# A change to a kernel

A Trainium2 kernel in raw Bass. Each change is traced through the code before it is run; then its result is given, and at the end why.

## The inputs

From the reference program:

~~~python
D_MODEL = 1024
BATCH = 1
SEQ = 256
DEPTH = 1
N_META = 16
D_SSD = D_MODEL
D_CONF = D_MODEL
D_MIX = D_SSD + D_CONF
SSD_HEADDIM = 64
SSD_HEADS = D_SSD // SSD_HEADDIM
SSD_GROUPS = 4
SSD_HPG = SSD_HEADS // SSD_GROUPS
SSD_STATE = 128
SSD_CONV = 4
SSD_CHUNK = 128
D_XBC = D_SSD + 2 * SSD_GROUPS * SSD_STATE
CONF_KERNEL = 31
D_IN = D_SSD + D_XBC + SSD_HEADS + 2 * D_CONF
PEER_HEADS = 8
PEER_NKEYS = 128
PEER_EXPERTS = PEER_NKEYS * PEER_NKEYS
PEER_DKEY = 256
PEER_TOPK = 16
PEER_BLOCK = 256
EPS = 1e-5
DEPTH_2 = 2
CHUNK = 64
Q_BLOCK = 128
N_MIXERS = 3
NEG_INF = -1e30
REL_BUCKETS = 32
REL_MAX_DIST = 128
REL_HEADS = 16
D_FF = 2816
A_HEADS = 8
A_HD = 64
A_VD = 2 * A_HD
B_HEADS = 16
B_Q_RANK = 256
B_KV_RANK = 256
B_VD = 64
IDX_HEADS = 8
IDX_DIM = 64
TOPK_MAX = 256
C_Q_HEADS = 16
C_KV_HEADS = 2
C_GROUP = C_Q_HEADS // C_KV_HEADS
C_HD = 64
WINDOW = 128
WINDOW_CHUNKS = -(-WINDOW // CHUNK)
C_BEHIND = WINDOW_CHUNKS * CHUNK
_drawn_inputs = setup_inputs
def setup_inputs(seed=0):
    out = dict(first_inputs(seed))
    for name, value in second_inputs(seed + 1).items():
        if name != "x":
            out[name + "_2"] = value
    return out
def setup_inputs(seed=0):
    import zlib
    import numpy as np
    out = dict(_drawn_inputs(seed))
    spreads = {}
    factors = {'ssd_D': 2.938, 'conf_ln_b': 2.92, 'b_q_norm_2': 8.0}
    for name, (base, spread) in spreads.items():
        noise = np.random.default_rng([zlib.crc32(name.encode()), seed]).standard_normal(out[name].shape)
        drawn = base * np.exp(spread * noise) if base else spread * noise
        out[name] = __import__('jax').numpy.asarray(drawn.astype(out[name].dtype))
    for name, factor in factors.items():
        out[name] = (out[name] * factor).astype(out[name].dtype)
    return out
~~~

## The kernel

This version passes the check below. Parts that the changes do not touch are left out, as marked.

~~~python
from contextlib import ExitStack
import numpy as np
import concourse.bass as bass
from concourse import mybir
F32 = mybir.dt.float32
F32R = mybir.dt.float32r
BF16 = mybir.dt.bfloat16
U32 = mybir.dt.uint32
ALU = mybir.AluOpType
ACT = mybir.ActivationFunctionType
AX = mybir.AxisListType.X
P = 128
D = 1024
KD = D // P
SEQ = 256
META = 16
T = META + SEQ
RING = 4
# ... lines 19 to 23 left out
EPS_1, EPS_2 = 1e-5, 1e-6
CONF_TAPS = 31
SSD_TAPS = 4
HEADS = 16
GROUPS = 4
# ... lines 29 to 51 left out
UNIT0, OUT0, UNITS, SPLIT0 = {}, {}, {}, {}
_u = _o = _v = 0
for _name, _units, _m, _outs, _nb in PHASES:
    UNIT0[_name], OUT0[_name], UNITS[_name], SPLIT0[_name] = _u, _o, _units, _v
# ... lines 56 to 97 left out
    half, exact = BUCKETS // 2, BUCKETS // 4
# ... lines 99 to 103 left out
def build(nc, a, out):
# ... lines 105 to 107 left out
    with ExitStack() as ctx:
        def sb(name, shape, dt=F32):
            return ctx.enter_context(nc.sbuf_tensor(name, shape, dt))
        def sem(name):
            return ctx.enter_context(nc.semaphore(name))
        with nc.sbuf_tensor("router", [P, KD * T], F32) as router:
            pass
        with nc.sbuf_tensor("hot_keys_2", [P, 2, 8, P], F32) as hot_b:
            pass
        h = sb("h", [P, KD, T])
        with nc.sbuf_tensor("high_digit", [P, P, 16], F32) as high_digit:
            with nc.sbuf_tensor("diff", [P, 2, 8, P], F32) as diff:
# ... lines 120 to 122 left out
        with nc.sbuf_tensor("hots", [P, KD * T], F32) as hots:
            pass
        with nc.sbuf_tensor("hid_parts", [P, 4, SEQ], F32R) as hid_parts:
            pass
        sq = sb("sq", [P, KD, T])
        rstd = sb("rstd", [P, T])
        std = sb("std", [P, T])
        with nc.sbuf_tensor("ring_lo", [P, RING, SLOT], F32R) as ring_lo:
# ... lines 131 to 138 left out
        ps = ctx.enter_context(nc.psum_tensor("ps", [P, 8, 512], F32))
        ident = con[:, CON["ident"]:CON["ident"] + P]
        def C(name, n=P):
            return con[:, CON[name]:CON[name] + n]
# ... lines 143 to 149 stand in the diff
            def __call__(self, *shape):
                n = int(np.prod(shape))
# ... lines 152 to 159 left out
        def bc(v, axis, n):
            shape = list(v.shape)
            shape.insert(axis, n)
            return v.unsqueeze(axis).broadcast_to(shape)
# ... lines 164 to 169 left out
        unit_done = sem("unit_done")
        acc_free = sem("acc_free")
# ... lines 172 to 179 left out
            def link(ins):
                count[0] += 1
                ins.then_inc(step, 1)
                eng.wait_ge(step, count[0])
# ... lines 184 to 192 left out
        slot_t = sb("slot_t", [P, 3, SEQ])
        onehot = slot_t[0:BUCKETS, :, :].rearrange("p a t -> p (a t)")[:, 0:REL]
        rel_w = slot_t[0:BUCKETS, :, :].rearrange("p a t -> p (a t)")[:, REL:REL + HEADS]
        with nc.sbuf_tensor("mixer_part", [P, P * SEQ - REL - 2 * KD * HEADS], F32):
            with nc.sbuf_tensor("w_dt_hi", [P, KD, HEADS], F32R) as w_dt_hi:
                with nc.sbuf_tensor("w_dt_lo", [P, KD, HEADS], F32R) as w_dt_lo:
                    pass
        with nc.sbuf_tensor("before", [P, GATED_AT], F32):
            with nc.sbuf_tensor("gated_hi", [P, FF_CHUNKS, T], F32R) as gated_hi:
                with nc.sbuf_tensor("gated_lo", [P, FF_CHUNKS, T], F32R) as gated_lo:
                    with nc.sbuf_tensor("o_hi", [P, KD, T], F32R) as o_hi:
                        with nc.sbuf_tensor("o_lo", [P, KD, T], F32R) as o_lo:
                            with nc.sbuf_tensor("w_heads_hi", [P, KD, 8], F32R) as w_heads_hi:
                                with nc.sbuf_tensor("w_heads_lo", [P, KD, 8], F32R) as w_heads_lo:
                                    pass
        big = sb("big", [P, P * SEQ])
        m1 = Carve(big, P * SEQ)
        glu = m1(KD, CONF_TAPS - 1 + T)
# ... lines 211 to 215 left out
        mix = m1(16, SEQ)
        y = mix[:, 0:KD, :]
        conf = mix[:, KD:2 * KD, :]
        w_dt = m1(KD, HEADS)
        dt_rows = m1(12, T)
        dt_tok = m1(3, 2 * HEADS)
        cum = m1(3, 3 * HEADS)
        dta_rows = m1(2, HEADS * P)
        xdt = m1(3, D)
        b_tok = m1(2, GROUPS * P)
        conv_at = m1.at
# ... lines 227 to 232 stand in the diff
        m1.at = gate_at
# ... lines 234 to 240 stand in the diff
        hid = big[:, :].rearrange("p (i t) -> p i t", t=SEQ)
# ... lines 242 to 246 left out
        SAFE = m2.at // SEQ // RING
# ... lines 248 to 256 left out
        hot_a = ht(2, 8, P)
# ... lines 258 to 260 left out
        bias = m3(HEADS, TILE_W)
# ... lines 262 to 299 left out
        assert m3.at <= GATED_AT + 2 * FF_CHUNKS * T
# ... lines 301 to 308 stand in the diff
        z_raw, y_norm = sem("z_raw"), sem("y_norm")
# ... lines 310 to 314 left out
        x_mm, ecs_done, dec_in, dec_done, m_done, cs_done, y_mm, y_done = [
            sem(n) for n in ("x_mm", "ecs_done", "dec_in", "dec_done", "m_done", "cs_done", "y_mm", "y_done")]
# ... lines 317 to 323 stand in the diff
            sem(n) for n in ("gate_in", "gate_exp", "route_done", "route_turned")]
# ... lines 325 to 332 stand in the diff
            sem(n) for n in ("rel_loaded", "u_mm", "u_copied", "u_spread", "mask_loaded", "bias_loaded", "bias_ready")]
# ... lines 334 to 355 left out
        def hid_sq(k):
            return glu[:, k, 0:SEQ]
# ... lines 358 to 438 left out
        def _(pe):
# ... lines 440 to 461 left out
            def normed(c0, c1=T):
                return lambda k: hw_hi[:, k, c0:c1], lambda k: hw_lo[:, k, c0:c1]
# ... lines 464 to 469 left out
            def summed_stats(norm, c0):
                pe.wait_ge(sq_sum, (KD - 1) * (SUMMED[norm] + 1))
                nc.tensor.matmul(ps[:, 4, c0:T], C("mean_d"), sq[:, 0, c0:T], start=True, stop=True).then_inc(stat_ready, 1)
            def bank_wait(name, i, banks):
                o = OUT0[name] + i
                pe.wait_ge(acc_free, o - banks + 1 if i >= banks else OUT0[name])
            def straight(name, i, parts, n, banks=4, normed_before=None):
# ... lines 477 to 493 stand in the diff
            def loop_3(name, parts, n, g0):
                u0, o0 = SPLIT0[name], OUT0[name]
                pe.wait_ge(acc_free, o0)
                with pe.Fori(0, UNITS[name] // 12) as it:
                    for s in range(12):
                        if s % 3 == 0:
                            pe.wait_ge(acc_free, it * 4 + (o0 + s // 3 - 3))
# ... lines 501 to 515 left out
                last = nc.tensor.matmul(ps[:, 4, 0:T], C("mean_d"), sq[:, 2 * k, :], start=k == 0, stop=k == KD // 2 - 1)
            last.then_inc(stat_ready, 1)
            def project_dt():
# ... lines 519 to 521 left out
                for k in range(KD):
                    nc.tensor.matmul(ps[0:HEADS, 4, 0:T], w_dt_hi[:, k, :], hw_hi[:, k, :], start=k == 0, stop=False)
                    nc.tensor.matmul(ps[0:HEADS, 4, 0:T], w_dt_hi[:, k, :], hw_lo[:, k, :], start=False, stop=False)
# ... lines 525 to 540 stand in the diff
                    nc.tensor.matmul(ps[0:n, 4, a0:a0 + HEADS], C("upper")[0:n, 0:n], r, start=True, stop=True)
                    nc.tensor.matmul(ps[0:n, 4, a0 + HEADS:a0 + 2 * HEADS], C("later")[0:n, 0:n], r, start=True, stop=True)
                    last = nc.tensor.matmul(ps[:, 4, a0 + 2 * HEADS:a0 + 3 * HEADS], C("ones")[0:n, :], r, start=True, stop=True)
# ... lines 544 to 624 left out
            for e in range(KD):
                if e < 3:
                    pe.wait_ge(glu_done, (13 + e) // 2 + 1)
                else:
                    pe.wait_ge(z_raw, e - 2)
                mixed("z", e, (16 + e) % 3, SEQ, normed(META))
# ... lines 631 to 642 stand in the diff
                    pe.wait_ge(slot_loaded[u % RING], (u // RING + 1) * 16)
                    if half and j >= 4:
                        pe.wait_ge(acc_free, OUT0["mix_out"] + j - 3)
                    for k in range(KD):
                        if j == 0:
                            pe.wait_ge(ready, k + 1)
                        last = nc.tensor.matmul(ps[:, (0, 1, 2, 5)[j % 4], (j // 4) * SEQ:(j // 4 + 1) * SEQ],
                                                ring[:, u % RING, k * P:(k + 1) * P], mix[:, KD * half + k, :],
                                                start=half == 0 and j < 4 and k == 0, stop=half == 1 and k == KD - 1,
# ... lines 652 to 664 stand in the diff
            last.then_inc(var_mm, 1)
            out_half(0, y_norm, (7,))
            out_half(1, mix_ready, range(KD))
            for e in range(16):
                straight("query", e, normed(META), SEQ, normed_before=None if e else 8 * NORM["peer"])
# ... lines 670 to 672 left out
            for t in range(2):
                for b in range(4):
                    i = 4 * t + b
                    pe.wait_ge(acc_free, OUT0["query"] + (16 if t else 4 * b + 4))
                    if i >= 2:
                        pe.wait_ge(s_done, i - 1)
                    for j in range(4):
                        last = nc.tensor.matmul(ps[:, 5 + i % 2, j * P:(j + 1) * P], q_t[:, 4 * b + j, t * P:(t + 1) * P],
# ... lines 681 to 705 stand in the diff
                b = s % PARTS
                pe.wait_ge(split_done, it * 4 + (SPLIT0["up"] + s + 1))
# ... lines 708 to 832 left out
            nc.tensor.matmul(ps[:, 2, 0:2], C("ones")[0:64, :], small[0:64, 0, 0:2], start=True, stop=True).then_inc(lam_mm, 1)
# ... lines 834 to 888 left out
                    last = nc.tensor.matmul(ps[:, 4, 0:T], C("mean_256"), sq[:, 2 * i + k, :], start=k == 0, stop=k == 1)
# ... lines 890 to 1020 left out
        def _(dve):
# ... lines 1022 to 1036 left out
            def low(name, c, it=0):
                part_low(V_, name, it, c)
# ... lines 1039 to 1092 left out
            def xbc_event(i):
# ... lines 1094 to 1098 left out
                for k in (2, 1, 0):
                    late = SSD_TAPS - 1 - k
                    ins = V_.scalar_tensor_tensor(acc[:, late:T], x[:, 0:T - late], V("ssd_w", i * 4 + k), acc[:, late:T],
# ... lines 1102 to 1120 left out
            dve.wait_ge(dt_funcs, 4)
            link(V_.tensor_tensor(R(5), R(5), R(7), ALU.mult))
            link(V_.tensor_tensor(R(5), R(5), R(6), ALU.add))
# ... lines 1124 to 1135 stand in the diff
                        relay(V_.tensor_scalar(sums[0], x, V("conf_w", j * CONF_TAPS), V("conf_b", j), ALU.mult, ALU.add))
                    elif k == 1:
                        relay(V_.tensor_scalar(sums[1], x, V("conf_w", j * CONF_TAPS + 1), None, ALU.mult))
                    else:
                        relay(V_.scalar_tensor_tensor(sums[k % 2], x, V("conf_w", j * CONF_TAPS + k), sums[k % 2],
                                                      ALU.mult, ALU.add), k == CONF_TAPS - 1)
# ... lines 1142 to 1148 stand in the diff
                if j == 0:
# ... lines 1150 to 1159 stand in the diff
            def copy_cum():
                dve.wait_ge(cum_exp, 2)
# ... lines 1162 to 1171 left out
            def keep_state(c):
                dve.wait_ge(state_mm, c + 1)
                for half in range(2):
                    dst = state[:, c, half * 512:(half + 1) * 512]
                    if c == 0:
                        ins = V_.tensor_copy(dst, ps[:, 5 + half, :])
                    else:
# ... lines 1179 to 1181 left out
                        ins = V_.tensor_tensor(dst, dst, ps[:, 5 + half, :], ALU.add)
                ins.then_inc(state_done, 1)
                dve.wait_ge(state_done, c + 1)
            def decay_in(i):
                c, g = 1 + i // 4, i % 4
                dve.wait_ge(x_mm, i + 1)
# ... lines 1188 to 1196 stand in the diff
                V_.tensor_tensor(dst, dst, bc(ps[:, (7, 3)[i % 2], 0:P], 1, 4), ALU.mult).then_inc(m_done, 1)
            def keep_y(i):
                c, g = 1 + i // 4, i % 4
                dve.wait_ge(y_mm, i + 1)
                for k in range(2):
                    j = 2 * g + k
                    ins = V_.scalar_tensor_tensor(y[:, j, (c - 1) * P:c * P], xbc[:, j, CHUNKS[c][0]:CHUNKS[c][0] + P],
# ... lines 1204 to 1212 left out
            for e in range(16):
                if e % 2:
                    gate_pair(e // 2)
                if 3 <= e < 6:
# ... lines 1217 to 1227 stand in the diff
                conv_taps(4)
            keep_y(7)
            dve.wait_ge(y_done, 8)
# ... lines 1231 to 1245 stand in the diff
            dve.wait_ge(cstd_done, 1)
            link(V_.reciprocal(rstd[:, 0:SEQ], std[:, 0:SEQ]))
            for k in range(KD):
                V_.tensor_tensor(conf[:, k, :], conf[:, k, :], rstd[:, 0:SEQ], ALU.mult).then_inc(ln_in, 1)
# ... lines 1250 to 1273 left out
                step(V_.tensor_tensor(pick, bc(place, 2, TOPK), bc(C("iota", TOPK), 1, TOPK), ALU.is_equal))
                step(V_.tensor_tensor(pick, pick, bc(table, 1, TOPK), ALU.mult))
                step(V_.tensor_reduce(dst, pick, AX, ALU.add))
            results, ahead = [0], [2]
# ... lines 1278 to 1307 left out
            link(V_.tensor_copy(low_u, exp_2))
# ... lines 1309 to 1373 stand in the diff
                V_.tensor_tensor(hid_parts[:, 2 + b, :], at(hid, it * 4 + c), hid_parts[:, b, :].bitcast(F32),
                                 ALU.subtract).then_inc(hid_split, 1)
# ... lines 1376 to 1646 left out
        def _(act):
# ... lines 1648 to 1678 left out
            R = lambda i: dt_rows[0:HEADS, i, :]
# ... lines 1680 to 1695 left out
            for e in range(4, 18):
# ... lines 1697 to 1699 left out
                if e == 15:
                    act.wait_ge(cum_mm, 1)
                    A_(cum[0:META, 0, HEADS:2 * HEADS], ps[0:META, 4, HEADS:2 * HEADS], ACT.Exp).then_inc(cum_exp, 1)
# ... lines 1703 to 1712 stand in the diff
                    A_(b_tok[0:n, e - 4, :], ps[0:n, 7, :], ACT.Copy).then_inc(btok_done, 1)
            def z_copy(e):
                act.wait_ge(unit_done, UNIT0["z"] + e + 1)
                A_(z[:, e, :], ps[:, (16 + e) % 3, 0:SEQ], ACT.Copy).then_inc(z_raw, 1)
            def row_exp(i):
                act.wait_ge(dec_in, i + 1)
# ... lines 1719 to 1722 left out
            for e in range(8):
                if e < 6:
# ... lines 1725 to 1740 stand in the diff
            act.wait_ge(var_mm, 1)
            A_(std[:, 0:SEQ], ps[:, 4, 0:SEQ], ACT.Sqrt, bias=eps[EPS_1]).then_inc(cstd_done, 1)
            for k in range(KD):
                act.wait_ge(ln_in, k + 1)
                A_(mix[:, KD + k, :], conf[:, k, :], ACT.Silu, bias=V("ln_b", k), scale=V("ln_g", k)).then_inc(mix_ready, 1)
            high("query", 0)
            high("query", 1)
# ... lines 1748 to 1753 left out
            for i in range(8):
# ... lines 1755 to 1769 stand in the diff
                        high("down", s + 2, it)
# ... lines 1771 to 1791 stand in the diff
            with act.Fori(0, UNITS["up"] // RING - 1) as it:
# ... lines 1793 to 1805 left out
            def ffn(f, c0):
                high(f"ffn{f}_in", 2)
                root(f"ffn{f}", c0, EPS_2)
                o0 = OUT0[f"ffn{f}_in"]
# ... lines 1810 to 1970 left out
            def b_exps(hd):
                act.wait_ge(b_soft_in, hd + 1)
                c = 8 * (hd % 2)
                for t, (a0, a1) in enumerate(((0, TILE_1), (TILE_1, TILE_W))):
                    s = soft_b[:, hd % 2, a0:a1]
                    ins = A_(s, s, ACT.Exp, bias=small_b[:, 0, c + 2 + t:c + 3 + t], accum_out=small_b[:, 0, c + 4 + t:c + 5 + t])
# ... lines 1977 to 1995 left out
            for j in range(KD):
# ... lines 1997 to 2000 left out
                act.wait_ge(acc_free, OUT0["b_out"] + j + 1)
                A_(sq[:, j, META:T], h[:, j, META:T], ACT.Square).then_inc(sq_ready, 1)
            ffn(4, META)
        @block.gpsimd
        def _(pool):
# ... lines 2006 to 2011 stand in the diff
                n = CHUNKS[c][1]
                pool.wait_ge(cum_exp, 2)
                pool.wait_ge(xdt_done, 2 * c + 2)
                nc.gpsimd.tensor_tensor(xdtd[0:n, c, :].rearrange("p (h d) -> p h d", d=64),
# ... lines 2016 to 2023 stand in the diff
                if 1 <= i < 7:
# ... lines 2025 to 2027 left out
                    pool.wait_ge(y_mm, i - 1)
# ... lines 2029 to 2034 stand in the diff
                    pool.wait_ge(sq_ready, 8 * NORM[norm] + k + 1)
                    if k > 1:
# ... lines 2037 to 2050 stand in the diff
            nc.gpsimd.memset(head_mean[:, :], 0.0).then_inc(means_made, 1)
            pool.wait_ge(means_made, 1)
# ... lines 2053 to 2056 left out
            nc.gpsimd.tensor_copy(q_mean[:, HEADS - 1:HEADS], C("mean_256", 1))
# ... lines 2058 to 2095 left out
    keys = np.stack([f["peer_sub_keys_1"][0], f["peer_sub_keys_2"][0]], 1).reshape(16, KEYS, P)
# ... lines 2097 to 2138 left out
~~~

## The check

Each version is built for the chip and then run in the instruction-level simulator with its race detector on. The run must end, and the outputs must be finite and agree with the reference within bounds. A version can fail by a data race, a semaphore race, a deadlock, NaN or inf, wrong values, a read of memory that it has not written, or a refusal by the build. The simulator fills memory that was never written with NaN and refuses most reads of bytes that still belong to an earlier tile.

## Change 1, to the kernel above

~~~diff
--- before.py
+++ after.py
@@ -143,7 +143,6 @@
         def V(name, j=0, rows=P):
             return vec[0:rows, VEC[name] + j:VEC[name] + j + 1]
         eps = {EPS_1: con[:, CON["eps"]:CON["eps"] + 1], EPS_2: con[:, CON["eps"] + 1:CON["eps"] + 2]}
-        TURN_AT = 28
         class Carve:
             def __init__(self, base, size):
                 self.base, self.at, self.size = base, 0, size
@@ -227,6 +226,8 @@
         ecs, dec_l = m1(2, 512), m1(2, 512)
         gate_at = m1.at
         cs_c = m1(2, 512)
+        products = m1(2, 512)
+        group_mean = m1(1, 2 * GROUPS - 1)[:, 0, :]
         m1_end = m1.at
         m1.at = state_at
         state = m1(2, D)
@@ -234,7 +235,9 @@
         gate_std = m1(GROUPS, SEQ)
         m1.at = conv_at
         conv = m1(4, T)
-        gate_rstd = gate_std
+        tap_sums = slot_t[:, 0:2, :].rearrange("p a t -> p (a t)")
+        VECTOR_TILES, POOL_TILES = (0, 1, 2, 3, 6, 7), (4, 5)
+        POOL_STEPS = CONF_TAPS // 2 + 1
         xdtd = Carve(sq[:, :, :].rearrange("p k t -> p (k t)"), KD * T)(2, D)
         u_rows = big[0:HEADS, P * SEQ - REL:P * SEQ]
         assert m1_end <= P * SEQ - REL - 2 * KD * HEADS
@@ -301,8 +304,8 @@
         m3.at = GATED_AT + 2 * (FF_CHUNKS + KD) * T + 2 * KD * 8
         v_b = m3(3, D)
         wdt_loaded, pads_clear = sem("wdt_loaded"), sem("pads_clear")
-        dt_mm, dt_sums, dt_funcs, dt_done, dt_turned, dt_copied = [
-            sem(n) for n in ("dt_mm", "dt_sums", "dt_funcs", "dt_done", "dt_turned", "dt_copied")]
+        dt_mm, dt_sums, dt_funcs = [
+            sem(n) for n in ("dt_mm", "dt_sums", "dt_funcs")]
         sig_ready, glu_done = sem("sig_ready"), sem("glu_done")
         sq_pair, hw_scaled, hw_high, narrow_high, narrow_low = [
             sem(n) for n in ("sq_pair", "hw_scaled", "hw_high", "narrow_high", "narrow_low")]
@@ -317,7 +320,7 @@
         gated_y, gsq_done, gstat, gstd_done = sem("gated_y"), sem("gsq_done"), sem("gstat"), sem("gstd_done")
         mean_mm, centred, csq_done, var_mm, cstd_done, ln_in, mix_ready = [
             sem(n) for n in ("mean_mm", "centred", "csq_done", "var_mm", "cstd_done", "ln_in", "mix_ready")]
-        conf_done = sem("conf_done")
+        conf_done, tap_products, tap_added = sem("conf_done"), sem("tap_products"), sem("tap_added")
         keys_loaded, s_mm, s_done, xn_ready = [
             sem(n) for n in ("keys_loaded", "s_mm", "s_done", "xn_ready")]
         gate_in, gate_exp, route_done, route_turned = [
@@ -325,8 +328,8 @@
         y_tok_ready, y_tok_half = sem("y_tok_ready"), sem("y_tok_half")
         gates_mm, gated_hid, y_acc = sem("gates_mm"), sem("gated_hid"), sem("y_acc")
         slots_ready = sem("slots_ready")
-        hot_dve, hot_act, hot_diff, hot_abs = [
-            sem(n) for n in ("hot_dve", "hot_act", "hot_diff", "hot_abs")]
+        hot_dve, hot_act, hot_diff, hot_abs, low_digit = [
+            sem(n) for n in ("hot_dve", "hot_act", "hot_diff", "hot_abs", "low_digit")]
         meta_loaded = sem("meta_loaded")
         u_saved = sem("u_saved")
         rel_loaded, u_mm, u_copied, u_spread, mask_loaded, bias_loaded, bias_ready = [
@@ -477,17 +480,16 @@
                 bank_wait(name, i, banks)
                 u = UNIT0[name] + i
                 split(SPLIT0[name] + i + 1, u % RING, acc_bank(i % banks, n), *parts, normed_before=normed_before)
-            def loop_8(name, parts, n, norm=None, c0=0, first=0, last=None):
+            def loop_8(name, parts, n, norm=None, c0=0):
                 u0, o0 = SPLIT0[name], OUT0[name]
-                if not first:
-                    pe.wait_ge(acc_free, o0)
+                pe.wait_ge(acc_free, o0)
                 if norm:
                     for s in range(RING):
                         pe.wait_ge(acc_free, o0 + s - 3)
                         split(u0 + s + 1, s, acc_bank(s, n), *parts, normed_before=8 * (NORM[norm] - 1) if s == 0 else None)
                         if s == 0:
                             summed_stats(norm, c0)
-                with pe.Fori(1 if norm else first, last or UNITS[name] // RING) as it:
+                with pe.Fori(1 if norm else 0, UNITS[name] // RING) as it:
                     for s in range(RING):
                         pe.wait_ge(acc_free, it * 4 + (o0 + s - 3))
                         split(it * 4 + (u0 + s + 1), s, acc_bank(s, n), *parts)
@@ -525,16 +527,16 @@
                     last = nc.tensor.matmul(ps[0:HEADS, 4, 0:T], w_dt_lo[:, k, :], hw_hi[:, k, :], start=False, stop=k == KD - 1)
                 last.then_inc(dt_mm, 1)
             def turn_dt():
-                pe.wait_ge(dt_done, 1)
+                pe.wait_ge(dt_sums, 3)
                 pe.wait_ge(u_copied, 2)
                 for c, (t0, n) in enumerate(CHUNKS):
                     for i, row in enumerate((10, 11)):
                         at0 = (2 * c + i) * HEADS
                         last = nc.tensor.transpose(ps[0:n, 4, at0:at0 + HEADS], dt_rows[0:HEADS, row, t0:t0 + n],
                                                    ident[0:HEADS, 0:HEADS])
-                last.then_inc(dt_turned, 1)
+                last.then_inc(dt_mm, 1)
             def cumulate():
-                pe.wait_ge(dt_copied, 1)
+                pe.wait_ge(dt_sums, 4)
                 for c, (t0, n) in enumerate(CHUNKS):
                     r = dt_tok[0:n, c, HEADS:2 * HEADS]
                     a0 = c * 3 * HEADS
@@ -631,12 +633,24 @@
                 if e < 7:
                     decay_rows(e + 1)
                 mix_step(e)
+            def conf_mean(i):
+                if i < len(VECTOR_TILES):
+                    pe.wait_ge(conf_done, i + 1)
+                else:
+                    pe.wait_ge(tap_added, POOL_STEPS * (i - len(VECTOR_TILES) + 1))
+                return nc.tensor.matmul(ps[:, 3, 0:SEQ], C("mean_d"), conf[:, (VECTOR_TILES + POOL_TILES)[i], :],
+                                        start=i == 0, stop=i == KD - 1)
+            pe.wait_ge(pads_clear, 4)
+            for j in range(KD):
+                pe.wait_ge(gsq_done, j + 1)
+                g = j // 2
+                last = nc.tensor.matmul(ps[0:GROUPS, 6, 0:SEQ], group_mean[:, GROUPS - 1 - g:2 * GROUPS - 1 - g], sq[:, j, META:T],
+                                        start=j == 0, stop=j == KD - 1)
+            last.then_inc(gstat, 1)
+            pe.wait_ge(gstd_done, 2)
             for g in range(GROUPS):
-                pe.wait_ge(gsq_done, 2 * g + 2)
-                for k in range(2):
-                    last = nc.tensor.matmul(ps[:, 6 + g // 2, (g % 2) * 256:(g % 2) * 256 + 256], C("mean_256"),
-                                            sq[:, 2 * g + k, META:T], start=k == 0, stop=k == 1)
-                last.then_inc(gstat, 1)
+                nc.tensor.matmul(ps[:, 7 - g // 2, (g % 2) * SEQ:(g % 2 + 1) * SEQ], ident[0:GROUPS, g:g + 1].broadcast_to([GROUPS, P]),
+                                 gate_std[0:GROUPS, 0, :], start=True, stop=True).then_inc(gstat, 1)
             def out_half(half, ready, tiles):
                 for j in tiles:
                     u = UNIT0["mix_out"] + KD * half + j
@@ -652,13 +666,11 @@
                                                 skip_group_check=True)
                     last.then_inc(unit_done, 1)
             pe.wait_ge(z_raw, KD)
-            out_half(0, y_norm, range(6))
-            for k in range(KD):
-                if k == KD - 1:
-                    out_half(0, y_norm, (6,))
-                pe.wait_ge(conf_done, k + 1)
-                last = nc.tensor.matmul(ps[:, 3, 0:SEQ], C("mean_d"), conf[:, k, :], start=k == 0, stop=k == KD - 1)
+            out_half(0, y_norm, range(5))
+            for i in range(KD):
+                last = conf_mean(i)
             last.then_inc(mean_mm, 1)
+            out_half(0, y_norm, (5, 6))
             for k in range(KD):
                 pe.wait_ge(csq_done, k + 1)
                 last = nc.tensor.matmul(ps[:, 4, 0:SEQ], C("mean_d"), hid_sq(k), start=k == 0, stop=k == KD - 1)
@@ -681,25 +693,27 @@
                                                 keys_t[:, 4 * b + j, :], start=True, stop=True)
                     last.then_inc(s_mm, 1)
             pe.wait_ge(xn_ready, KD)
-            loop_8("down", normed(META), SEQ, last=TURN_AT)
+            loop_8("down", normed(META), SEQ)
             pe.wait_ge(route_done, 1)
             for i, v in enumerate((exp_1, exp_high, gate, exp_low)):
                 for t in range(2):
                     dst = ps[:, 4 + (2 * i + t) // 4, ((2 * i + t) % 4) * P:((2 * i + t) % 4 + 1) * P]
                     last = nc.tensor.transpose(dst, v[:, t, :], ident)
             last.then_inc(route_turned, 1)
-            loop_8("down", normed(META), SEQ, first=TURN_AT)
-            pe.wait_ge(acc_free, OUT0["up"])
-            for n in range(SEQ // 8):
-                b = n % 2
+            def gates(n, b, first):
                 pe.wait_ge(hot_dve, n + 1)
                 pe.wait_ge(hot_act, n + 1)
-                if n >= 2:
+                if not first:
                     pe.wait_ge(gated_hid, n - 1)
                 for i in range(8):
-                    last = nc.tensor.matmul(ps[:, 2 * b + i // 4, (i % 4) * P:(i % 4 + 1) * P], hot_b[:, b, i, :],
+                    last = nc.tensor.matmul(ps[:, 4 + 2 * b + i // 4, (i % 4) * P:(i % 4 + 1) * P], hot_b[:, b, i, :],
                                             hot_a[:, b, i, :], start=True, stop=True)
                 last.then_inc(gates_mm, 1)
+            gates(0, 0, True)
+            gates(1, 1, True)
+            with pe.Fori(1, SEQ // 16) as it:
+                gates(it * 2, 0, False)
+                gates(it * 2 + 1, 1, False)
             pe.wait_ge(acc_free, OUT0["ffn1_in"])
             pe.wait_ge(gated_hid, SEQ // 8)
             def up_unit(it, s, start, stop):
@@ -1124,12 +1138,13 @@
             link(V_.tensor_scalar(R(8), R(1), 0.0, None, ALU.max))
             link(V_.tensor_tensor(R(10), R(8), R(5), ALU.add))
             link(V_.tensor_scalar(R(8), R(10), dt_rows[0:HEADS, 9, 0:1], None, ALU.mult))
-            V_.tensor_scalar(R(11), R(8), -1.0, None, ALU.mult).then_inc(dt_done, 1)
+            V_.tensor_scalar(R(11), R(8), -1.0, None, ALU.mult).then_inc(dt_sums, 1)
             tap = [0]
             def conv_taps(n):
                 sums = (ps[:, 4, 0:SEQ], ps[:, 4, SEQ:2 * SEQ])
-                for at_tap in range(tap[0], min(tap[0] + n, KD * CONF_TAPS)):
-                    j, k = at_tap // CONF_TAPS, at_tap % CONF_TAPS
+                for at_tap in range(tap[0], min(tap[0] + n, len(VECTOR_TILES) * CONF_TAPS)):
+                    i, k = at_tap // CONF_TAPS, at_tap % CONF_TAPS
+                    j = VECTOR_TILES[i]
                     x = glu[:, j, META + k:META + k + SEQ]
                     if k == 0:
                         dve.wait_ge(glu_done, j + 1)
@@ -1142,7 +1157,7 @@
                     if k == CONF_TAPS - 1:
                         link(V_.tensor_copy(conf[:, j, :], sums[0]))
                         V_.tensor_tensor(conf[:, j, :], conf[:, j, :], sums[1], ALU.add).then_inc(conf_done, 1)
-                        dve.wait_ge(conf_done, j + 1)
+                        dve.wait_ge(conf_done, i + 1)
                 tap[0] += n
             def gate_pair(j):
                 dve.wait_ge(sig_ready, j + 1)
@@ -1150,10 +1165,10 @@
                     dve.wait_ge(pads_clear, 1)
                 V_.tensor_tensor(glu[:, j, CONF_TAPS - 1:], ps[:, 2 * j % 3, 0:T], sig[:, j % 2, :], ALU.mult).then_inc(glu_done, 1)
             def copy_dt():
-                dve.wait_ge(dt_turned, 1)
+                dve.wait_ge(dt_mm, 2)
                 V_.tensor_copy(dt_tok[0:META, 0, :], ps[0:META, 4, 0:2 * HEADS])
-                V_.tensor_copy(dt_tok[:, 1:3, :], ps[:, 4, 2 * HEADS:6 * HEADS].rearrange("p (c n) -> p c n", c=2)).then_inc(dt_copied, 1)
-                dve.wait_ge(dt_copied, 1)
+                V_.tensor_copy(dt_tok[:, 1:3, :], ps[:, 4, 2 * HEADS:6 * HEADS].rearrange("p (c n) -> p c n", c=2)).then_inc(dt_sums, 1)
+                dve.wait_ge(dt_sums, 4)
                 for c in range(2):
                     V_.tensor_copy(dta_rows[:, c, :].rearrange("p (h l) -> p h l", l=P),
                                    bc(dt_tok[:, 1 + c, HEADS:2 * HEADS], 2, P)).then_inc(dta_spread, 1)
@@ -1188,9 +1203,10 @@
                 dst = dec_l[:, i % 2, :].rearrange("p (r l) -> p r l", l=P)
                 if i >= 2:
                     dve.wait_ge(y_mm, i - 1)
-                link(V_.tensor_tensor(dst, ps[:, 5 + i % 2, :].rearrange("p (r l) -> p r l", l=P),
-                                      bc(cum[:, c, 4 * g:4 * g + 4], 2, P), ALU.add))
-                V_.tensor_tensor(dst, dst, bc(C("causal"), 1, 4), ALU.add).then_inc(dec_in, 1)
+                for r in range(4):
+                    ins = V_.scalar_tensor_tensor(dst[:, r, :], ps[:, 5 + i % 2, r * P:(r + 1) * P], cum[:, c, 4 * g + r:4 * g + r + 1],
+                                                  C("causal"), ALU.add, ALU.add)
+                ins.then_inc(dec_in, 1)
             def decay_out(i):
                 dve.wait_ge(dec_done, i + 1)
                 dst = dec_l[:, i % 2, :].rearrange("p (r l) -> p r l", l=P)
@@ -1217,11 +1233,11 @@
                     scale_x(e - 3)
                 if e in (9, 11):
                     keep_state((e - 9) // 2)
-                if e % 2:
-                    conv_taps(11 if e < 6 else 14)
+                if e % 2 and e < 15:
+                    conv_taps(14)
             for i in range(8):
                 decay_in(i)
-                conv_taps(3)
+                conv_taps(4)
                 if i >= 1:
                     keep_y(i - 1)
                 decay_out(i)
@@ -1231,15 +1247,15 @@
             for j in range(KD):
                 dve.wait_ge(z_ready, j + 1)
                 V_.tensor_tensor(y[:, j, :], y[:, j, :], z[:, j, :], ALU.mult).then_inc(gated_y, 1)
-            conv_taps(17)
-            for half in range(2):
-                dve.wait_ge(gstd_done, half + 1)
-                for g in (2 * half, 2 * half + 1):
-                    link(V_.reciprocal(gate_rstd[:, g, :], gate_std[:, g, :]))
-                    for j in (2 * g, 2 * g + 1):
-                        V_.scalar_tensor_tensor(mix[:, j, :], y[:, j, :], V("ssd_norm", j), gate_rstd[:, g, :],
-                                                ALU.mult, ALU.mult).then_inc(y_norm, 1)
-            conv_taps(KD * CONF_TAPS - tap[0])
+            conv_taps(6)
+            dve.wait_ge(gstd_done, 1)
+            V_.reciprocal(gate_std[0:GROUPS, 0, :], gate_std[0:GROUPS, 0, :]).then_inc(gstd_done, 1)
+            for j in range(KD):
+                g = j // 2
+                dve.wait_ge(gstat, g // 2 * 2 + 3)
+                V_.scalar_tensor_tensor(mix[:, j, :], y[:, j, :], V("ssd_norm", j), ps[:, 7 - g // 2, (g % 2) * SEQ:(g % 2 + 1) * SEQ],
+                                        ALU.mult, ALU.mult).then_inc(y_norm, 1)
+            conv_taps(len(VECTOR_TILES) * CONF_TAPS - tap[0])
             dve.wait_ge(mean_mm, 1)
             for k in range(KD):
                 V_.tensor_tensor(conf[:, k, :], conf[:, k, :], ps[:, 3, 0:SEQ], ALU.subtract).then_inc(centred, 1)
@@ -1309,65 +1325,57 @@
             link(V_.tensor_scalar(low_u, low_u, 7, None, ALU.bitwise_and))
             link(V_.tensor_copy(exp_low, low_u))
             link(V_.tensor_tensor(exp_high, exp_2, exp_low, ALU.subtract))
-            assert ahead[0] <= RING * TURN_AT - 2
-            while ahead[0] < RING * TURN_AT - 2:
+            while ahead[0] % RING != 2:
                 low("down", ahead[0])
                 ahead[0] += 1
+            with dve.Fori(ahead[0] // RING, UNITS["down"] // RING) as it:
+                for s in range(RING):
+                    low("down", s + 2, it)
             dve.wait_ge(gate_exp, 1)
             sums = gsum.rearrange("p t h -> p (t h)")
             link(V_.tensor_reduce(sums, g3, AX, ALU.add))
             link(V_.reciprocal(sums, sums))
             V_.tensor_tensor(g3, g3, bc(sums, 2, TOPK), ALU.mult).then_inc(route_done, 1)
-            for s in range(4):
-                low("down", RING * TURN_AT - 2 + s)
             dve.wait_ge(route_turned, 1)
             flat = slot_t.rearrange("p a t -> p (a t)")
-            low_keys = std[:, 0:SEQ]
             V_.tensor_copy(flat[:, 0:512], ps[:, 4, :])
-            V_.tensor_copy(flat[:, 512:768], ps[:, 5, 0:256])
-            V_.tensor_copy(low_keys, ps[:, 5, 256:512]).then_inc(slots_ready, 1)
+            V_.tensor_copy(flat[:, 512:768], ps[:, 5, 0:256]).then_inc(slots_ready, 1)
+            gate_low = ps[:, 0:4, :].rearrange("p b (t k) -> p (b t) k", k=8)
+            dve.wait_ge(acc_free, OUT0["up"])
+            link(V_.tensor_tensor(gate_low, bc(ps[:, 5, 256:512], 2, 8), bc(C("iota", 8), 1, SEQ), ALU.is_equal))
             dve.wait_ge(slots_ready, 1)
-            gate_low = ps[:, 4:8, :].rearrange("p b (t k) -> p (b t) k", k=8)
-            def low_digits(q):
-                toks = slice(64 * q, 64 * q + 64)
-                v = gate_low[:, toks, :]
-                link(V_.tensor_tensor(v, bc(low_keys[:, toks], 2, 8), bc(C("iota", 8), 1, 64), ALU.is_equal))
-                link(V_.tensor_tensor(v, v, bc(slot_t[:, 2, toks], 2, 8), ALU.mult))
-            for q in range(4):
-                low("down", RING * TURN_AT + 2 + q)
-                low_digits(q)
-            with dve.Fori(TURN_AT + 1, UNITS["down"] // RING) as it:
-                for s in range(RING):
-                    low("down", s + 2, it)
-            def high_digits(q):
-                at_tok = 64 * (q % 2)
-                link(V_.tensor_tensor(high_digit[:, at_tok:at_tok + 64, :], bc(slot_t[:, 1, 64 * q:64 * q + 64], 2, 16),
-                                      bc(C("iota_8", 16), 1, 64), ALU.is_equal))
-            def one_hots(n):
-                if n >= 2:
+            V_.tensor_tensor(gate_low, gate_low, bc(slot_t[:, 2, :], 2, 8), ALU.mult).then_inc(low_digit, 1)
+            dve.wait_ge(low_digit, 1)
+            def high_digits(tile):
+                link(V_.tensor_tensor(high_digit[:, :, :], bc(slot_t[:, 1, tile * P:(tile + 1) * P], 2, 16),
+                                      bc(C("iota_8", 16), 1, P), ALU.is_equal))
+            high_digits(0)
+            def one_hots(n, tile, at_tok, b):
+                if not (isinstance(n, int) and n < 2):
                     dve.wait_ge(gates_mm, n - 1)
-                at_tok = 8 * (n % 16)
-                V_.tensor_tensor(hot_b[:, n % 2, :, :].rearrange("p t (a k) -> p t a k", k=8),
-                                 bc(high_digit[:, at_tok:at_tok + 8, :], 3, 8), bc(gate_low[:, 8 * n:8 * n + 8, :], 2, 16),
+                at_g = at_tok + tile * P
+                high = high_digit[:, at_tok:at_tok + 8, :] if isinstance(n, int) else high_digit[:, bass.ds(at_tok, 8), :]
+                low_g = gate_low[:, at_g:at_g + 8, :] if isinstance(n, int) else gate_low[:, bass.ds(at_g, 8), :]
+                V_.tensor_tensor(hot_b[:, b, :, :].rearrange("p t (a k) -> p t a k", k=8), bc(high, 3, 8), bc(low_g, 2, 16),
                                  ALU.mult).then_inc(hot_dve, 1)
-            def gate_hidden(n):
+            def gate_hidden(n, tok, b):
                 dve.wait_ge(gates_mm, n + 1)
-                v = hid[:, :, 8 * n:8 * n + 8]
-                b = n % 2
-                V_.tensor_tensor(v, v, ps[:, 2 * b:2 * b + 2, :].rearrange("p c (t i) -> p i (c t)", i=P),
+                v = hid[:, :, tok:tok + 8] if isinstance(n, int) else hid[:, :, bass.ds(tok, 8)]
+                V_.tensor_tensor(v, v, ps[:, 4 + 2 * b:6 + 2 * b, :].rearrange("p c (t i) -> p i (c t)", i=P),
                                  ALU.mult).then_inc(gated_hid, 1)
-            dve.wait_ge(unit_done, UNIT0["up"])
-            high_digits(0)
-            one_hots(0)
-            one_hots(1)
-            high_digits(1)
-            for n in range(SEQ // 8):
-                gate_hidden(n)
-                if n in (8, 16):
-                    dve.wait_ge(hot_dve, n)
-                    high_digits(n // 8 + 1)
-                if n + 2 < SEQ // 8:
-                    one_hots(n + 2)
+            for tile in range(2):
+                n0 = tile * P // 8
+                if tile:
+                    high_digits(tile)
+                one_hots(n0, tile, 0, 0)
+                one_hots(n0 + 1, tile, 8, 1)
+                with dve.Fori(0, P // 16 - 1) as it:
+                    gate_hidden(it * 2 + n0, it * 16 + tile * P, 0)
+                    one_hots(it * 2 + (n0 + 2), tile, it * 16 + 16, 0)
+                    gate_hidden(it * 2 + (n0 + 1), it * 16 + (tile * P + 8), 1)
+                    one_hots(it * 2 + (n0 + 3), tile, it * 16 + 24, 1)
+                gate_hidden(n0 + P // 8 - 2, tile * P + P - 16, 0)
+                gate_hidden(n0 + P // 8 - 1, tile * P + P - 8, 1)
             def hidden_low(it, c):
                 dve.wait_ge(hid_hi_done, it * 4 + (c + 1))
                 b = c % PARTS
@@ -1703,10 +1711,34 @@
                     A_(cum[:, 1, HEADS:3 * HEADS], ps[:, 4, 4 * HEADS:6 * HEADS], ACT.Exp).then_inc(cum_exp, 1)
             xbc_silu(14)
             xbc_silu(15)
+            made = [0]
+            def tap_product(n):
+                for at_step in range(made[0], min(made[0] + n, len(POOL_TILES) * POOL_STEPS)):
+                    i, p = at_step // POOL_STEPS, at_step % POOL_STEPS
+                    j = POOL_TILES[i]
+                    if p == 0:
+                        act.wait_ge(glu_done, j + 1)
+                        if i == 0:
+                            act.wait_ge(pads_clear, 1)
+                        else:
+                            act.wait_ge(tap_added, POOL_STEPS * i)
+                    elif p >= 3:
+                        act.wait_ge(tap_added, POOL_STEPS * i + p - 2)
+                    for k in range(2 * p, min(2 * p + 2, CONF_TAPS)):
+                        dst = (products[:, p % 2, :] if p else tap_sums)[:, (k % 2) * SEQ:(k % 2 + 1) * SEQ]
+                        x, w = glu[:, j, META + k:META + k + SEQ], V("conf_w", j * CONF_TAPS + k)
+                        if k == 0:
+                            ins = A_(dst, x, ACT.Identity, bias=V("conf_b", j), scale=w)
+                        else:
+                            ins = A_(dst, x, ACT.Copy, scale=w)
+                    ins.then_inc(tap_products, 1)
+                made[0] += n
             for e in range(16):
                 high("conf", e + 2)
                 if e % 2:
                     conf_sigmoid(e // 2)
+                if e >= 10:
+                    tap_product(1)
                 if 4 <= e < 6:
                     n = CHUNKS[e - 4][1]
                     act.wait_ge(turned, 3 * (e - 4) + 3)
@@ -1725,16 +1757,21 @@
                     high("z", e + 2)
                 row_exp(e)
                 z_copy(e)
+                tap_product(2)
             act.wait_ge(z_raw, KD)
+            def gated_square(j):
+                act.wait_ge(gated_y, j + 1)
+                A_(sq[:, j, META:T], y[:, j, :], ACT.Square).then_inc(gsq_done, 1)
             for e in range(8):
                 A_(z[:, e, :], z[:, e, :], ACT.Silu).then_inc(z_ready, 1)
-            for j in range(KD):
-                act.wait_ge(gated_y, j + 1)
-                A_(sq[:, j, META:T], y[:, j, :], ACT.Square).then_inc(gsq_done, 1)
-            act.wait_ge(gstat, 2)
-            A_(gate_std[:, 0:2, :].rearrange("p g t -> p (g t)"), ps[:, 6, :], ACT.Sqrt, bias=eps[EPS_1]).then_inc(gstd_done, 1)
-            act.wait_ge(gstat, 4)
-            A_(gate_std[:, 2:4, :].rearrange("p g t -> p (g t)"), ps[:, 7, :], ACT.Sqrt, bias=eps[EPS_1]).then_inc(gstd_done, 1)
+                if e >= 3:
+                    gated_square(e - 3)
+            A_(std[:, 0:1], eps[EPS_1], ACT.Sqrt)
+            for j in range(5, KD):
+                gated_square(j)
+            act.wait_ge(gstat, 1)
+            A_(gate_std[0:GROUPS, 0, :], ps[0:GROUPS, 6, 0:SEQ], ACT.Sqrt, bias=eps[EPS_1][0:GROUPS]).then_inc(gstd_done, 1)
+            tap_product(len(POOL_TILES) * POOL_STEPS - made[0])
             for k in range(KD):
                 act.wait_ge(centred, k + 1)
                 A_(hid_sq(k), conf[:, k, :], ACT.Square).then_inc(csq_done, 1)
@@ -1755,15 +1792,6 @@
                 t, b = i // 4, i % 4
                 act.wait_ge(s_mm, i + 1)
                 A_(scores[:, t, 4 * b:4 * b + 4, :].rearrange("p j k -> p (j k)"), ps[:, 5 + i % 2, :], ACT.Copy).then_inc(s_done, 1)
-            def hots_act(n):
-                b = n % 2
-                rows = hot_a[:, b, :, :].rearrange("p i k -> p (i k)")
-                act.wait_ge(hot_diff, n + 1)
-                if n >= 2:
-                    act.wait_ge(gates_mm, n - 1)
-                A_(rows, diff[:, b, :, :].rearrange("p i k -> p (i k)") if n >= 2 else rows, ACT.Abs).then_inc(hot_abs, 1)
-                act.wait_ge(hot_abs, n + 1)
-                A_(rows, rows, ACT.Relu, bias=C("ones", 1), scale=-1.0).then_inc(hot_act, 1)
             def hidden(first, last):
                 with act.Fori(first, last) as it:
                     for s in range(RING):
@@ -1771,21 +1799,30 @@
                         act.wait_ge(unit_done, it * RING + (UNIT0["down"] + s + 1))
                         A_(at(hid, it * RING + s), ps[:, s, 0:SEQ], ACT.Gelu).then_inc(acc_free, 1)
             act.wait_ge(s_mm, 8)
-            hidden(0, TURN_AT - 1)
+            hidden(0, SAFE)
             act.wait_ge(gate_in, 1)
             g = gate.rearrange("p t k -> p (t k)")
             A_(g, g, ACT.Exp).then_inc(gate_exp, 1)
-            hidden(TURN_AT - 1, P // RING - 1)
-            hots_act(0)
-            hots_act(1)
-            hidden(P // RING - 1, P // RING)
+            hidden(SAFE, P // RING)
             def hidden_high(it, c):
                 if not (isinstance(it, int) and it * 4 + c < PARTS):
                     act.wait_ge(unit_done, it * 4 + (UNIT0["up"] + c - 1))
                 A_(hid_parts[:, c % PARTS, :], at(hid, it * 4 + c), ACT.Copy).then_inc(hid_hi_done, 1)
+            def hots_act(n, b, first):
+                rows = hot_a[:, b, :, :].rearrange("p i k -> p (i k)")
+                if not first:
+                    act.wait_ge(gates_mm, n - 1)
+                act.wait_ge(hot_diff, n + 1)
+                A_(rows, diff[:, b, :, :].rearrange("p i k -> p (i k)"), ACT.Abs).then_inc(hot_abs, 1)
+                act.wait_ge(hot_abs, n + 1)
+                A_(rows, rows, ACT.Relu, bias=C("ones", 1), scale=-1.0).then_inc(hot_act, 1)
             act.dma_start(bias_rows.rearrange("h (q r) -> h q r", r=REL), bc(u_table, 1, P)).then_inc(u_spread, 16)
-            for n in range(2, SEQ // 8):
-                hots_act(n)
+            act.wait_ge(slots_ready, 1)
+            hots_act(0, 0, True)
+            hots_act(1, 1, True)
+            with act.Fori(1, SEQ // 16) as it:
+                hots_act(it * 2, 0, False)
+                hots_act(it * 2 + 1, 1, False)
             act.wait_ge(gated_hid, SEQ // 8)
             hidden_high(0, 0)
             hidden_high(0, 1)
@@ -2006,6 +2043,9 @@
             nc.gpsimd.memset(glu[:, :, 0:CONF_TAPS - 1], 0.0).then_inc(pads_clear, 1)
             pool.wait_ge(con_loaded, 32)
             nc.gpsimd.tensor_copy(ident_bf[:, :], ident).then_inc(pads_clear, 1)
+            nc.gpsimd.memset(group_mean, 0.0).then_inc(pads_clear, 1)
+            pool.wait_ge(pads_clear, 3)
+            nc.gpsimd.tensor_copy(group_mean[:, GROUPS - 1:GROUPS], C("mean_256", 1)).then_inc(pads_clear, 1)
             for e in range(UNITS["xbc"] + 10):
                 part_low(nc.gpsimd, "xbc", 0, e)
             for c in range(2):
@@ -2016,8 +2056,24 @@
                                         xdt[0:n, c, :].rearrange("p (h d) -> p h d", d=64),
                                         bc(cum[0:n, c, HEADS:2 * HEADS], 2, 64), ALU.mult).then_inc(xdtd_done, 1)
                 part_low(nc.gpsimd, "conf", 0, 10 + c)
+            added = [0]
+            def tap_add(n):
+                for at_step in range(added[0], min(added[0] + n, len(POOL_TILES) * POOL_STEPS)):
+                    i, p = at_step // POOL_STEPS, at_step % POOL_STEPS + 1
+                    if p > 1:
+                        pool.wait_ge(tap_added, POOL_STEPS * i + p - 1)
+                    if p < POOL_STEPS:
+                        m = 512 if p < POOL_STEPS - 1 else SEQ
+                        pool.wait_ge(tap_products, POOL_STEPS * i + p + 1)
+                        nc.gpsimd.tensor_tensor(tap_sums[:, 0:m], tap_sums[:, 0:m], products[:, p % 2, 0:m], ALU.add).then_inc(tap_added, 1)
+                    else:
+                        nc.gpsimd.tensor_tensor(conf[:, POOL_TILES[i], :], tap_sums[:, 0:SEQ], tap_sums[:, SEQ:2 * SEQ],
+                                                ALU.add).then_inc(tap_added, 1)
+                added[0] += n
             for e in range(12, 18):
                 part_low(nc.gpsimd, "conf", 0, e)
+                if e >= 14:
+                    tap_add(1)
             for i in range(8):
                 c, g = 1 + i // 4, i % 4
                 t0 = CHUNKS[c][0]
@@ -2029,6 +2085,8 @@
                 nc.gpsimd.tensor_tensor(cs_c[:, i % 2, :].rearrange("p (r l) -> p r l", l=P),
                                         ecs[:, i % 2, :].rearrange("p (r l) -> p r l", l=P),
                                         bc(xbc[:, 12 + g, t0:t0 + P], 1, 4), ALU.mult).then_inc(cs_done, 1)
+                tap_add(2)
+            tap_add(len(POOL_TILES) * POOL_STEPS - added[0])
             def sum_squares(norm, c0):
                 at0 = (KD - 1) * SUMMED[norm]
                 for k in range(1, KD):
@@ -2037,14 +2095,18 @@
                         pool.wait_ge(sq_sum, at0 + k - 1)
                     nc.gpsimd.tensor_tensor(sq[:, 0, c0:T], sq[:, 0, c0:T], sq[:, k, c0:T], ALU.add).then_inc(sq_sum, 1)
             sum_squares("peer", META)
+            def distances(n, tok, b, first):
+                if not first:
+                    pool.wait_ge(hot_abs, n - 1)
+                keys = slot_t[:, 0, tok:tok + 8] if isinstance(tok, int) else slot_t[:, 0, bass.ds(tok, 8)]
+                nc.gpsimd.tensor_tensor(diff[:, b, :, :], bc(C("iota"), 1, 8), bc(keys, 2, P),
+                                        ALU.subtract).then_inc(hot_diff, 1)
             pool.wait_ge(slots_ready, 1)
-            for n in range(SEQ // 8):
-                if n == 2:
-                    pool.wait_ge(unit_done, UNIT0["up"])
-                if n >= 4:
-                    pool.wait_ge(hot_abs, n - 1)
-                nc.gpsimd.tensor_tensor((diff if n >= 2 else hot_a)[:, n % 2, :, :], bc(C("iota"), 1, 8),
-                                        bc(slot_t[:, 0, 8 * n:8 * n + 8], 2, P), ALU.subtract).then_inc(hot_diff, 1)
+            distances(0, 0, 0, True)
+            distances(1, 8, 1, True)
+            with pool.Fori(1, SEQ // 16) as it:
+                distances(it * 2, it * 16, 0, False)
+                distances(it * 2 + 1, it * 16 + 8, 1, False)
             sum_squares("ffn1", 0)
             nc.gpsimd.memset(pair_mean[:, :], 0.0)
             nc.gpsimd.memset(q_mean[:, :], 0.0)
~~~

### Trace

1. Hunks in order.
- TURN_AT is dropped. `products` and `group_mean` are carved from `big`; `tap_sums` views `slot_t`; conv tiles split into VECTOR_TILES and POOL_TILES.
- `dt_done`/`dt_copied` fold into `dt_sums`, `dt_turned` into `dt_mm`. `tap_products`, `tap_added`, `low_digit` are added.
- PE: `loop_8` loses first/last; gate mean goes to bank 6 rows 0:4, then a spread into banks 7 and 6; `conf_mean` uses bank 3; route transposes follow all of "down"; `gates` uses banks 4-7 in a Fori.
- DVE: conv taps on six tiles, fused `decay_in`, gate reciprocal on four rows, Fori one-hots, `gate_low` in banks 0-3.
- ACT: `tap_product`, early `gated_square`, one Sqrt of four rows, hidden split at SAFE, Fori `hots_act`.
- Pool: `group_mean`, `tap_add`, Fori `distances`.

2. Space. `cs_c` takes 1024 floats at `gate_at`; `products` and `group_mean` follow with 1031. `gate_std = m1(GROUPS, SEQ)` restarts at `gate_at` and takes 1024, so it covers `cs_c` exactly and stops before `products`. The limit on `m1_end` is asserted; several carves are left out, so that sum cannot be formed.

3. dt semaphores. The last dt op makes `dt_sums` 3 only if two increments precede it in unprinted lines. `copy_dt` then waits for 4 after its own increment, which agrees. The producer is DVE throughout. `dt_mm` is 1 from `project_dt` and 2 from `turn_dt`, both PE. Nothing printed disagrees.

4. `group_mean`. Pool increments `pads_clear` at the glu memset (1), ident (2), the memset (3), then waits for 3 and copies column 3 (4). PE waits for 4. For g=0 the slice is 3:7, with the value at local column 0; for g=3 it is 0:4, at local column 3. Row g therefore sums its own two tiles and adds zero for the rest: right, with start only at j=0.

5. Gate spread. `gstat` 1 releases ACT's Sqrt (`gstd_done` 1), DVE's reciprocal makes it 2, and PE then writes bank 7 for g=0,1 and bank 6 for g=2,3. Could PE overwrite bank 6 while ACT reads it? `pe.wait_ge(gstd_done, 2)` follows that read. DVE waits `g // 2 * 2 + 3`: 3 for bank 7, 5 for bank 6, so a whole bank is finished before it is read. That meets the Trainium skill's PSUM page, which counts collisions per bank and quadrant. The stationary operand is an ident column broadcast, giving row g on all partitions. The tensor_tensor part has only one PSUM input.

6. Tap counts. POOL_STEPS is 16. Step p=0 writes both halves of `tap_sums`; p=15 holds k=30 only, and Pool uses m=256 there. Pool p waits `tap_products` 16i+p+1, which is step p done. ACT p>=3 waits `tap_added` 16i+p-2, the last reader of `products[p%2]`. For i=1, p=0 waits 16, after Pool's final sum into conf. Each chained Pool add waits for the previous one. These counts agree.

7. Does ACT waiting on Pool lock? In the conf loop ACT makes p=0 at e=10 and p=3 at e=13, which waits `tap_added` 1. Pool adds p=1 after its e=14 low part; that needs ACT's high 14, issued at e=12. ACT e=15 waits 3; Pool e=16 needs high 16, issued at e=14. glu_done 5 needs sigmoid 4, issued at e=9. No cycle.

8. The z loop: ACT e=0 does p=6 and 7, waiting 4 and 5. Pool has 4 after its conf lows; i=0 adds p=5, needing product 6, already made. Middle trip e=5: step 16 waits 16; Pool has 14 after i=4 and i=5 adds 15 and 16. Pool i=5's ecs comes from `row_exp(5)`, which stands before the tap. At e=7, p=5 waits 19, which Pool i=7 gives from product 20. The remainder, 10 ACT steps and 12 Pool steps, interleaves the same way.

9. `tap_sums` lies over onehot. Is that still read? ACT passed `cum_mm`, after `cumulate`, after `turn_dt`, which waited `u_copied` 2. That closes it.

10. DVE conv: 7×14=98, then each i adds 4 plus the context `conv_taps(4)`, giving 162; then 6, then the last 18: 186 = 6×31. Tile 7 starts at 155, after all gate pairs. `conf_mean` writes bank 3 only after `out_half`'s y_norm waits, so the last `decay_out` read is past. The sum starts at i=0 and stops at i=7, with no other bank-3 matmul between.

11. `decay_in`: four fused ops write disjoint rows, and the last increments; (ps+cum)+causal keeps its order. The removed link guarded a dependence that no longer exists.

12. Route and hidden. DVE lows resume at ahead≡2 and end at unit 129, as ACT's highs do. Two questions arise. Are gate, exp_1 and the others outside the tiles written by `hidden(SAFE, P // RING)`, which runs before the transposes? And is `ahead` at most 4·SAFE+2 when `gate_in` is raised? The deciding carves and routing lines are left out. SAFE is taken from `m2.at` before later allocations, which fits its name as a boundary, so no fault is shown.

13. Slots. Slot_t copies and the bank 5 read follow `route_turned`. `gate_low` covers banks 0-3, 64 tokens each, after `acc_free` OUT0["up"]. `gates` writes banks 4 and 5 after `hot_dve` 1, hence after bank 5's read. Pool's first `diff` write waits only `slots_ready`; the transposes follow every down matmul, and MATMULs complete in program order, so the old `unit_done` wait is implied. ACT now waits `slots_ready` too.

14. One-hot loops. Each DVE tile runs it 0..6: gate 0..13, one_hots 2..15, then gates 14 and 15. Max at_tok is 120. Does `high_digits(1)` overwrite live rows? `gate_hidden(15)` waited `gates_mm` 16, which needed `hot_dve` 16, so the reads are complete. one_hots(16) waits `gates_mm` 15. PE it=1..15 gives n=2..31, `gated_hid` n-1; ACT waits `gates_mm` n-1; Pool waits `hot_abs` n-1. All match double buffering, and the totals reach 32.

15. Weighing: no fault followed to its end. Residual risk is step 12's unseen carve and the unseen `dt_sums` count. The riskiest new access is ACT refilling `products` while Pool reads it, closed by `act.wait_ge(tap_added, POOL_STEPS * i + p - 2)`. The forecast is that the version should pass.

Verdict before the run: it passes the check (chance of passing: 77 in 100).

### Result

The version passed the check.

## Why change 1 passed

A near version failed with a data race:

~~~text
PsumBankConflict: PSUM bank conflict (core 0): DVE READ(ps) and the earlier PE WRITE(ps) both use PSUM bank 7, partitions 0-31, and nothing orders them: the earlier instruction is PE instruction #1159 and engine DVE is only synchronized with PE instructions through #1158.
Prior Instruction I-2305 :  PE Matmult out=[dt.float32@ps_set+3840:[[4096, 128], [1, 256]]] in=[dt.float32@big_set+29504:[[32768, 4], [1, 256]], dt.float32@con_set+1:[[1298, 4], [0, 128]]] start_tensor_calc=True stop_tensor_calc=True tile_size=(32, 128) tile_position=(0, 0)  update:S[gstat]++1
[cut]
~~~

From that version to this one:

~~~diff
--- before.py
+++ after.py
@@ -639,5 +639,5 @@
                 else:
                     pe.wait_ge(tap_added, POOL_STEPS * (i - len(VECTOR_TILES) + 1))
-                return nc.tensor.matmul(ps[:, 4, 0:SEQ], C("mean_d"), conf[:, (VECTOR_TILES + POOL_TILES)[i], :],
+                return nc.tensor.matmul(ps[:, 3, 0:SEQ], C("mean_d"), conf[:, (VECTOR_TILES + POOL_TILES)[i], :],
                                         start=i == 0, stop=i == KD - 1)
             pe.wait_ge(pads_clear, 4)
@@ -674,5 +674,5 @@
             for k in range(KD):
                 pe.wait_ge(csq_done, k + 1)
-                last = nc.tensor.matmul(ps[:, 3, 0:SEQ], C("mean_d"), hid_sq(k), start=k == 0, stop=k == KD - 1)
+                last = nc.tensor.matmul(ps[:, 4, 0:SEQ], C("mean_d"), hid_sq(k), start=k == 0, stop=k == KD - 1)
             last.then_inc(var_mm, 1)
             out_half(0, y_norm, (7,))
@@ -1253,5 +1253,5 @@
             for j in range(KD):
                 g = j // 2
-                dve.wait_ge(gstat, g + 2)
+                dve.wait_ge(gstat, g // 2 * 2 + 3)
                 V_.scalar_tensor_tensor(mix[:, j, :], y[:, j, :], V("ssd_norm", j), ps[:, 7 - g // 2, (g % 2) * SEQ:(g % 2 + 1) * SEQ],
                                         ALU.mult, ALU.mult).then_inc(y_norm, 1)
@@ -1259,5 +1259,5 @@
             dve.wait_ge(mean_mm, 1)
             for k in range(KD):
-                V_.tensor_tensor(conf[:, k, :], conf[:, k, :], ps[:, 4, 0:SEQ], ALU.subtract).then_inc(centred, 1)
+                V_.tensor_tensor(conf[:, k, :], conf[:, k, :], ps[:, 3, 0:SEQ], ALU.subtract).then_inc(centred, 1)
             dve.wait_ge(cstd_done, 1)
             link(V_.reciprocal(rstd[:, 0:SEQ], std[:, 0:SEQ]))
@@ -1777,5 +1777,5 @@
                 A_(hid_sq(k), conf[:, k, :], ACT.Square).then_inc(csq_done, 1)
             act.wait_ge(var_mm, 1)
-            A_(std[:, 0:SEQ], ps[:, 3, 0:SEQ], ACT.Sqrt, bias=eps[EPS_1]).then_inc(cstd_done, 1)
+            A_(std[:, 0:SEQ], ps[:, 4, 0:SEQ], ACT.Sqrt, bias=eps[EPS_1]).then_inc(cstd_done, 1)
             for k in range(KD):
                 act.wait_ge(ln_in, k + 1)
~~~

The place that could break most easily is the read of the spread gate scale. PE writes it as two matmuls per bank, g=0 and g=1 in bank 7, g=2 and g=3 in bank 6, and each increments `gstat`. The group mean has already made `gstat` 1, so the spreads make it 2, 3, 4 and 5. `dve.wait_ge(gstat, g // 2 * 2 + 3)` waits 3 for bank 7 and 5 for bank 6, so both writes to a bank are complete before DVE reads either half.

The near version waited `g + 2`. At g=0 that is 2, which leaves the g=1 matmul unordered with DVE's bank 7 read. The message names this write: offset 3840 is 7·512+256, and `con_set+1` is one column past `con_set`, consistent with ident column 1. The columns differ, but the rule is per bank and quadrant; the message and the Trainium skill's PSUM page agree.

The near version also put `conf_mean` in bank 4, where `conv_taps` still keeps its `sums` for the last 18 taps after the y_norm work. That is a likely second conflict, which the message does not name. Bank 3 in `conf_mean` removes it.

On a chip. No chip run of this version is shown, and a pass in the simulator leaves that open.

The trace in hindsight. Step 5 decided it: it counted `gstat` to 3 and 5 and said "a whole bank is finished before it is read", exactly what the near version lacked. Recounted: 98+64+6+18 = 186 taps; ACT has 10 steps left and Pool 12; one-hot pairs total 32. Step 10 placed `conf_mean` in bank 3 but did not weigh bank 4, which holds the tap sums. Step 15 ranked the `products` refill as riskiest, while the near run points to the `gstat` wait. Steps 2, 3 and 12 rested on left-out carves, `dt_sums` increments and routing lines; the pass settles these for the simulator only.

To carry over. When several matmuls fill one PSUM bank in parts and another engine reads it part by part, check that each wait covers the last write to that bank and quadrant that does not itself wait for the read, not just the part being read.
